# A change to a kernel

A Trainium2 kernel in Tile for eight cores. Each change is traced through the code before it is run; then its result is given, and at the end why.

## The inputs

From the reference program:

~~~python
D_MODEL = 1024
BATCH = 1
SEQ = 1024
DEPTH = 1
HEAD_DIM = 64
ATT_HEADS = 8
ATT_WIDTH = ATT_HEADS * HEAD_DIM
RWKV_HEADS = 8
RWKV_WIDTH = RWKV_HEADS * HEAD_DIM
MIX_WIDTH = ATT_WIDTH + RWKV_WIDTH
D_FF = 2816
N_DIRS = 2
DECAY_LORA = 64
ICLR_LORA = 64
GATE_LORA = 128
DILATED_PATTERNS = ((128, 1), (512, 4), (2048, 16))
ROPE_THETA = 10000.0
NORM_EPS = 1e-6
GN_EPS = 64e-5
ATT_IN = 3 * ATT_WIDTH
RWKV_IN = 3 * RWKV_WIDTH + N_DIRS * DECAY_LORA + N_DIRS * ICLR_LORA + GATE_LORA
IN_WIDTH = ATT_IN + RWKV_IN
kernel_name = "hymba_rwkv7_dilated_macaron_block"
_drawn_inputs = setup_float32
def setup_float32(seed: int = 0) -> dict:
    key = jax.random.key(0)
    keys = iter(jax.random.split(key, 40))
    def rnd(shape, scale):
        return scale * jax.random.normal(next(keys), (DEPTH,) + shape, jnp.float32)
    def gain(shape):
        return 1.0 + rnd(shape, 0.05)
    def unif(shape, lo, hi):
        return jax.random.uniform(next(keys), (DEPTH,) + shape, jnp.float32, lo, hi)
    x = jax.random.normal(next(keys), (BATCH, SEQ, D_MODEL), jnp.float32)
    return {
        "x": x,
        "ffn1_pre_g": gain((D_MODEL,)),
        "ffn1_w_gate": rnd((D_MODEL, D_FF), D_MODEL ** -0.5),
        "ffn1_w_up": rnd((D_MODEL, D_FF), D_MODEL ** -0.5),
        "ffn1_w_down": rnd((D_FF, D_MODEL), D_FF ** -0.5),
        "ffn1_post_g": gain((D_MODEL,)),
        "mix_pre_g": gain((D_MODEL,)),
        "w_in": rnd((D_MODEL, IN_WIDTH), D_MODEL ** -0.5),
        "rwkv_mu_prev": unif((RWKV_IN,), 0.0, 0.5),
        "rwkv_mu_next": unif((RWKV_IN,), 0.0, 0.5),
        "rwkv_w0": unif((N_DIRS, RWKV_WIDTH), -4.0, 1.0),
        "rwkv_w2": rnd((N_DIRS, DECAY_LORA, RWKV_WIDTH), 0.5 * DECAY_LORA ** -0.5),
        "rwkv_a0": rnd((N_DIRS, RWKV_WIDTH), 0.3),
        "rwkv_a2": rnd((N_DIRS, ICLR_LORA, RWKV_WIDTH), 0.5 * ICLR_LORA ** -0.5),
        "rwkv_g2": rnd((GATE_LORA, RWKV_WIDTH), GATE_LORA ** -0.5),
        "rwkv_k_k": 0.85 + rnd((RWKV_WIDTH,), 0.05),
        "rwkv_k_a": gain((RWKV_WIDTH,)),
        "rwkv_r_k": rnd((RWKV_HEADS, HEAD_DIM), 0.1),
        "rwkv_lnx_w": gain((RWKV_WIDTH,)),
        "rwkv_lnx_b": rnd((RWKV_WIDTH,), 0.02),
        "attn_out_g": gain((ATT_WIDTH,)),
        "w_out": rnd((MIX_WIDTH, D_MODEL), MIX_WIDTH ** -0.5),
        "mix_post_g": gain((D_MODEL,)),
        "ffn2_pre_g": gain((D_MODEL,)),
        "ffn2_w_gate": rnd((D_MODEL, D_FF), D_MODEL ** -0.5),
        "ffn2_w_up": rnd((D_MODEL, D_FF), D_MODEL ** -0.5),
        "ffn2_w_down": rnd((D_FF, D_MODEL), D_FF ** -0.5),
        "ffn2_post_g": gain((D_MODEL,)),
    }
def setup_float32(seed=0):
    import zlib
    import numpy as np
    out = dict(_drawn_inputs(seed))
    spreads = {}
    factors = {'rwkv_w2': 4.219,
     'rwkv_k_k': 123.809,
     'rwkv_k_a': 2.857,
     'rwkv_lnx_w': 3.8,
     'rwkv_lnx_b': 23.374,
     'ffn2_post_g': 3.939,
     'attn_out_g': 3.042,
     'rwkv_r_k': 4.221}
    for name, (base, spread) in spreads.items():
        noise = np.random.default_rng([zlib.crc32(name.encode()), seed]).standard_normal(out[name].shape)
        drawn = base * np.exp(spread * noise) if base else spread * noise
        out[name] = __import__('jax').numpy.asarray(drawn.astype(out[name].dtype))
    for name, factor in factors.items():
        out[name] = (out[name] * factor).astype(out[name].dtype)
    return out
def setup_inputs():
    return {k: jnp.asarray(v).astype(jnp.bfloat16) for k, v in setup_float32(0).items()}
~~~

## The kernel

This version passes the check below. Parts that the changes do not touch are left out, as marked.

~~~python
import math
import ml_dtypes
import numpy as np
import concourse.bass as bass
from concourse import mybir
from concourse.libnrt import PhysicalAddress, logical_to_physical_core_id
from concourse.replica_groups import get_dma_mask_from_physical
A = mybir.AluOpType
F = mybir.ActivationFunctionType
X = mybir.AxisListType.X
BF = mybir.dt.bfloat16
F32 = mybir.dt.float32
GRP = [list(range(8))]
D, FF, H, HD, S = 1024, 2816, 8, 64, 1024
ALL = ("core_a", "core_b", "hbm")
CW = math.exp(-0.5)
KAPPA = 1.194731830736173
def _route(arm, src, dst):
    base = arm.logical - arm.logical % 8
    ps, pd = (logical_to_physical_core_id(base + r) for r in (src, dst))
    pa = PhysicalAddress.from_phys(pd)
    return dict(pid=pa.pnc, routing_id=pa.rid, dma_engine_mask=get_dma_mask_from_physical(ps, pd))
def _engines(arm, src, dst):
    return _route(arm, src, dst)["dma_engine_mask"].bit_count()
# ... lines 25 to 42 left out
def _consts():
    p = np.arange(128)
    ident = np.eye(128)
# ... lines 46 to 65 left out
    bias = np.array([-1e30, 0.0, 6.625, 10.5])[cnt]
    parts = dict(ident=ident, sel_r=sel_r, sel_k=sel_k, i64=i64,
                 mm=np.concatenate([-lt, le], 1), mn=np.concatenate([lt, le], 1), mx=-gt,
                 u0=np.concatenate(us[0:2], 1), u1=np.concatenate(us[2:4], 1),
                 cos=cosqk, sin=sinqk, bias=bias)
    off, o = {}, 0
    for k, v in parts.items():
        off[k] = (o, o + v.shape[1])
        o += v.shape[1]
    md = np.zeros((8, 8, 128))
    for j in range(8):
        md[j, j, :] = -1.0
    return np.concatenate(list(parts.values()), 1).astype(ml_dtypes.bfloat16), off, md.reshape(8, 1024).astype(ml_dtypes.bfloat16)
def kernel(tc, ins, outs):
    nc = tc.nc
    PE, V, ACT, G, SP = nc.tensor, nc.vector, nc.scalar, nc.gpsimd, nc.sync
# ... lines 82 to 84 left out
    mdram = nc.inline_tensor(mdata, name="kmd")
    ncon = cdata.shape[1]
    EARLY = off['cos'][0]
    from contextlib import ExitStack
    with ExitStack() as top:
# ... lines 90 to 95 left out
        xs2 = wp1.tile([128, 2, D], BF, name="xs2")
        pid = SP.partition_id()
        par = pid % 2
        for j in range(2):
            o_ = par * 128 if j == 0 else 128 - par * 128
            SP.dma_start(out=xs2[:, j, :], in_=ins["x"][0][bass.ds(o_, 128), :])
        xs = xs2[:, 0, :]
        con = cp.tile([128, EARLY], BF, name="con")
        ACT.dma_start(out=con[:, 0:128], in_=cdram[:, 0:128])
        def C(k):
            a, b = off[k]
            return con[:, a:b] if b <= EARLY else con2[:, a - EARLY:b - EARLY]
        mhalf = cp.tile([128, 8], F32, name="mhalf")
        G.memset(mhalf[:], -0.5)
        def gcol(name, eng=SP):
            b = cp.tile([128, 8], BF, name=name + "_gb")
            eng.dma_start(out=b[:], in_=ins[name][0].rearrange("(k p) -> p k", p=128))
            return b
        def grow(name, n=D, pool=cp):
            t = pool.tile([128, n], BF, name=name + "_gr")
            SP.dma_start(out=t[:], in_=ins[name][0:1, :].broadcast_to([128, n]))
            return t
        gp1 = gcol("ffn1_pre_g", ACT)
        gp1f = cp.tile([128, 8], F32, name="gp1f")
        G.tensor_copy(gp1f[:], gp1[:])
        yall = cp.tile([128, 8, 128], BF, name="yall")
        SYNC = mybir.DependencyInfo(mybir.DependencyClass.Sync, mybir.DependencyReason.DATA)
        NOSYNC = mybir.DependencyInfo(mybir.DependencyClass.NoSync, mybir.DependencyReason.DATA)
        def after(d_, trig):
            tc.add_manual_dep(d_.ins, trig.ins.name, SYNC, reason="collective first")
        def gate(trig):
            g = sp.tile([1, 1], F32, name="gate_t", bufs=4)
            m = G.memset(g[:], 0.0)
            tc.add_manual_dep(m.ins, trig.ins.name, NOSYNC, reason="behind the send")
            return m
        def rstd_of(ss):
            v = sp.tile([128, 1], F32, name="rs_v", bufs=2)
            V.scalar_tensor_tensor(v[:], ss[:, 0:1], 1e-6, ss[:, 1:2], A.add, A.add)
            r = sp.tile([128, 1], F32, name="rs_r", bufs=2)
            G.tensor_tensor(r[:], v[:], mhalf[:, 0:1], A.pow)
            return r
        def warm(alloc, rhs, n):
            t = alloc()
            for _ in range(n):
                PE.matmul(t[:], C("ident"), rhs, start=True, stop=True)
        HH = [slice(0, 512), slice(512, 1024)]
        def sumsq(srcs):
            ss = sp.tile([128, 2], F32, name="ss", bufs=2)
            for i in range(2):
                junk = sp.tile([128, 512], BF, name="junk", bufs=2)
                ACT.activation(junk[:], srcs[i], F.Square, scale=1.0 / 32, accum_out=ss[:, i:i + 1])
            return ss
        def transpose_in(xn, gb, psum, tag):
            hT = []
            for i in range(2):
                pt = psum.tile([128, 4, 128], BF, name="ptr", tag=tag)
                for k in range(4):
                    PE.transpose(pt[:, k, :], xn[i][:, k * 128:(k + 1) * 128], C("ident"))
                t = sp.tile([128, 4, 128], BF, name=f"hT{i}")
                d_ = V.tensor_tensor(t[:], pt[:], gb[:, 4 * i:4 * i + 4].unsqueeze(2).broadcast_to([128, 4, 128]), A.mult)
                hT.append(t)
                evac = d_
            return (lambda k: hT[k // 4][:, k % 4, :]), evac
        def postnorm(pf, gq, src, scale, dst):
            pg, ss = [], sumsq([p[:] for p in pf])
            for i in range(2):
                t = sp.tile([128, 512], F32, name="pn_t", bufs=2)
                V.scalar_tensor_tensor(t[:], pf[i][:], scale, gq[:, HH[i]], A.mult, A.mult)
                pg.append(t)
            r = rstd_of(ss)
            for i in range(2):
                V.scalar_tensor_tensor(dst[i][:], pg[i][:], r[:], src[:, HH[i]], A.mult, A.add)
            def fin(keep, then):
                for i in range(2):
                    d_ = V.scalar_tensor_tensor(keep[:, HH[i]], pg[i][:], r[:], src[:, HH[i]], A.mult, A.add)
                    tc.add_manual_dep(d_.ins, then.ins.name, NOSYNC, reason="the projection first")
            return fin
        wi = wip.tile([128, 8, 3456], BF, name="wi")
        F1 = [(0, 2), (2, 3), (5, 3), (8, 3)]
        src_g = ins["ffn1_w_gate"][0].rearrange("(k p) n -> p k n", p=128)
        src_u = ins["ffn1_w_up"][0].rearrange("(k p) n -> p k n", p=128)
        src_d = ins["ffn1_w_down"][0].rearrange("(c p) n -> p c n", p=128)
        wgu = []
        for i, (f0, nf) in enumerate(F1):
            t = wp1.tile([128, 2, 8, nf * 128], BF, name=f"wgu{i}")
            wgu.append(t)
        wd1 = wp1.tile([128, 11, D], BF, name="wd1")
        win = ins["w_in"][0].rearrange("(k p) n -> p k n", p=128)
        prow = cp.tile([16, 128], BF, name="prow")
        G.memset(prow[:], 0.0)
        wbd = cp.tile([128, 2, 128], BF, name="wbd")
        G.memset(wbd[:], 0.0)
        w0r = cp.tile([1, 128], BF, name="w0r")
        g2s = cp.tile([128, 64], BF, name="g2s")
        lnw, lnb, ago = (cp.tile([128, 64], BF, name=n_) for n_ in ("lnw", "lnb", "ago"))
        gpm, gp2 = cp.tile([128, 8], BF, name="gpm"), cp.tile([128, 8], BF, name="gp2")
        gq1 = wp1.tile([128, D], BF, name="gq1")
        on128, on64 = cp.tile([128, 128], BF, name="on128"), cp.tile([64, 1], BF, name="on64")
        on1, onf = cp.tile([1, 128], BF, name="on1"), cp.tile([128, 128], F32, name="onf")
# ... lines 195 to 218 left out
        def load(o_, i_, n=2):
            d_ = SP.dma_start(out=o_, in_=i_)
            for _ in range(min(n, len(small))):
                a_, b_ = small.pop(0)
                SP.dma_start(out=a_, in_=b_)
            return d_
        def load_wi(a_, b_, g=None):
            d_ = load(wi[:, :, a_:b_], win[:, :, a_:b_], 3)
            if g is not None:
                after(d_, g)
# ... lines 229 to 239 left out
        fall = [wp1.tile([128, 512], BF, name=f"fall{i}") for i in range(2)]
        fmine = [wp1.tile([128, 512], BF, name=f"fmine{i}") for i in range(2)]
        h1 = sp.tile([128, D], F32, name="h1")
        with tc.psum_pool(name="f1a", bufs=1) as pfp, tc.psum_pool(name="f1b", bufs=3) as ps:
            hT2 = wp1.tile([128, 8, 2, 128], BF, name="hT2")
            for j in range(2):
                pt = ps.tile([128, 8, 128], BF, name="ptr", tag="gu")
# ... lines 247 to 255 left out
            rdf, rbc = wp1.tile([128, 2, 128], F32, name="rdf"), wp1.tile([128, 2, 128], F32, name="rbc")
            for j in range(2):
                ss = sp.tile([128, 1], F32, name="ss1", bufs=2)
                junk = wp1.tile([128, D], BF, name="junk1", bufs=2)
                ACT.activation(junk[:], xs2[:, j, :], F.Square, scale=1.0 / 32, accum_out=ss[:])
                V.tensor_scalar(ss[:], ss[:], 1e-6, None, A.add)
                r = sp.tile([128, 1], F32, name="rs_r", bufs=2)
                G.tensor_tensor(r[:], ss[:], mhalf[:, 0:1], A.pow)
                V.tensor_scalar(rdf[:, j], C("ident"), r[:], None, A.mult)
            aT = wp1.tile([128, 11, 256], BF, name="aT1")
            gus = []
            for i, (f0, nf) in enumerate(F1):
                for j in range(nf):
                    gu = ps.tile([128, 2, 256], F32, name="gu")
# ... lines 270 to 274 left out
                    if f0 + j == 1:
                        pr = pfp.tile([128, 256], F32, name="pr")
# ... lines 277 to 280 left out
                    for c, gu in gus:
                        gn = wp1.tile([128, 2, 256], F32, name="gn", bufs=2)
                        V.tensor_tensor(gn[:], gu[:], rbc[:].rearrange("p a b -> p (a b)").unsqueeze(1).broadcast_to([128, 2, 256]), A.mult)
                        sl = wp1.tile([128, 256], BF, name="sl", bufs=2)
# ... lines 285 to 287 left out
            pf2 = [[pfp.tile([128, 512], F32, name=f"pf{j}{i}") for i in range(2)] for j in range(2)]
            def down(j, hh, last=True):
                for c in range(11):
                    PE.matmul(pf2[j][hh][:], aT[:, c, 128 * j:128 * j + 128],
                              wd1[:, c, hh * 512:(hh + 1) * 512], start=(c == 0), stop=(c == 10 and last))
            with tc.collective(replica_groups=GRP, shared_outs=[f_[:] for f_ in fall], sems=2, stream="pair") as cc:
                for hh in range(2):
                    down(1, hh)
                    if hh == 0:
                        ACT.activation(fmine[hh][:], pf2[1][hh][:], F.Copy)
                    else:
                        V.tensor_copy(fmine[hh][:], pf2[1][hh][:])
                for arm in tc.SwitchCoreId([mybir.EngineType.Pool], n=128):
                    me = arm.logical % 8
                    for hh in range(2):
                        trig = cc.remote_dma(fall[hh][:], fmine[hh][:], remote_sem=cc.sems[hh], **_route(arm, me, me ^ 1))
                    for hh in range(2):
                        cc.wait_inc(cc.sems[hh], _engines(arm, me ^ 1, me), acquire=[fall[hh][:]])
                g1 = G.tensor_copy(sp.tile([1, 1], BF, name="gate_b")[:], fmine[1][0:1, 0:1])
            for hh in range(2):
                down(0, hh, False)
            for hh in range(2):
                PE.matmul(pf2[0][hh][:], C("ident"), fall[hh][:], start=False, stop=True)
            for o in (2048, 0, 512, 1024):
                load_wi(o, o + 512, g1)
            warm(lambda: ps.tile([128, 512], F32, name="wu", tag="gu"), fall[1][:], 15)
            pcp = ps.tile([128, 16], BF, name="pcp", tag="gu")
            PE.transpose(pcp[:], prow[:], con[0:16, 0:16])
            pcol, pcb, cen = cp.tile([128, 16], F32, name="pcol"), cp.tile([128, 16], BF, name="pcb"), cp.tile([128, 5], F32, name="cen")
            ACT.activation(pcol[:], pcp[:], F.Copy)
            ACT.activation(pcb[:], pcp[:], F.Copy)
            G.tensor_tensor(cen[:, 0:3], pcol[:, 0:3], pcol[:, 3:6], A.add)
            G.tensor_tensor(cen[:, 3:5], pcol[:, 6:10:2], pcol[:, 7:10:2], A.add)
            G.tensor_scalar(cen[:], cen[:], -1.0, 1.0, A.mult, A.add)
            a0c, kkc, kac = (pcol[:, i:i + 1] for i in range(10, 13))
            omka = cp.tile([128, 1], F32, name="omka")
            G.tensor_scalar(omka[:], kac, -1.0, 1.0, A.mult, A.add)
            dum = sp.tile([1, 1], F32, name="dum")
            hb = [sp.tile([128, 512], BF, name=f"hb{i}") for i in range(2)]
# ... lines 327 to 331 left out
        ex2 = ex2s.enter_context(tc.sbuf_pool(name="ex2", bufs=1, reuse_waits="tile"))
        con2 = ex.tile([128, ncon - EARLY], BF, name="con2")
        mdt = ex.tile([8, 1024], BF, name="mdt")
        everyR = ex2.tile([128, 8, 192], BF, name="everyR")
        everyA = ex.tile([128, 8, 196], BF, name="everyA")
        lall = ex2.tile([128, 8, 3, 130], BF, name="lall")
        mineR = wip.tile([128, 8, 192], BF, name="mineR")
        mineA = wip.tile([128, 8, 196], BF, name="mineA")
        lm = wip.tile([128, 3, 130], BF, name="lm")
        lt_ = wip.tile([128, 384], BF, name="lt_")
        G.memset(lm[:], 0.0)
        qT, kT = ex.tile([128, 1024], BF, name="qT"), ex.tile([128, 1024], BF, name="kT")
        for t in (qT, kT):
            G.memset(t[64:128, :], 0.0)
        G.memset(kT[64:72, :], 1.0)
        G.memset(mineA[:, :, 192:196], 1.0)
        HF = [slice(0, 64), slice(64, 128)]
        v3 = lambda ap: ap.rearrange("p (a b) -> p a b", b=128)
        c16 = lambda ap: ap.rearrange("p (c t) -> p c t", t=64)
        cs = lambda c: slice(64 * c, 64 * c + 64)
        hs = lambda h: slice(512 * h, 512 * h + 512)
        bc = lambda k, n: C(k).unsqueeze(1).broadcast_to([128, n, off[k][1] - off[k][0]])
        def E(name, shape=(128, 1024), dt=BF):
            pool = ex if name in ("dv", "zv", "sgd", "prod", "AR", "be", "ka", "DC") else ex2
            return pool.tile(list(shape), dt, name=name, tag=dict(tmp="th", kka="kx").get(name, name))
        with tc.psum_pool(name="zps", bufs=7) as zp, tc.psum_pool(name="zpt", bufs=1) as zpt:
            hT, evac = transpose_in(hb, gpm, zp, "zt")
            rz = rstd_of(sumsq([t[:] for t in hb]))
            ACT.activation(dum[:], rz[0:1, :], F.Sigmoid)
            keep(h1, evac)
            def zcols(o, n, behind=None):
                zt = zp.tile([128, 512], F32, name="zt")
                for k in range(8):
                    d_ = PE.matmul(zt[:, 0:n], hT(k), wi[:, k, o:o + n], start=(k == 0), stop=(k == 7))
                    if behind is not None and k == 0:
                        tc.add_manual_dep(d_.ins, behind.ins.name, NOSYNC, reason="lora first")
                return zt
            zt = zcols(3072, 384)
            ACT.activation(lt_[:], zt[:, 0:384], F.Copy, scale=rz[:])
            def zout(o, dst, on_act, behind=None):
                zt = zcols(o, 512, behind)
                z3 = zt[:].rearrange("p (c d) -> p c d", d=64)
                if on_act:
                    ACT.activation(dst, z3, F.Copy, scale=rz[:])
                else:
                    V.tensor_scalar(dst, z3, rz[:], None, A.mult)
            zout(1536, mineR[:, :, 0:64], False)
            zl = zpt.tile([128, 3, 128], BF, name="zl")
            for l in range(3):
                zt_i = PE.transpose(zl[:, l, :], lt_[:, 128 * l:128 * l + 128], C("ident"))
            for l in range(3):
                ACT.activation(lm[:, l, 1:129], zl[:, l, :], F.Copy, scale=cen[:, l:l + 1])
            for l in range(3):
                V.scalar_tensor_tensor(lm[:, l, 2:130], zl[:, l, :], pcol[:, l:l + 1], lm[:, l, 2:130], A.mult, A.add)
                V.scalar_tensor_tensor(lm[:, l, 0:128], zl[:, l, :], pcol[:, 3 + l:4 + l], lm[:, l, 0:128], A.mult, A.add)
            with tc.collective(replica_groups=GRP, shared_outs=[everyR[:], lall[:], everyA[:]], sems=3) as cc:
                r1, r2, r3 = cc.sems
                cc.remote_dma_broadcast_einops(lall[:].rearrange("p r l f -> p r (l f)"), lm[:].rearrange("p l f -> p (l f)"),
                                               remote_sem=r2, repeat="R p f -> S p R f")
                for j, o in ((2, 2560), (1, 2048)):
                    zout(o, mineR[:, :, 64 * j:64 * j + 64], True, zt_i)
                cc.remote_dma_broadcast_einops(everyR[:], mineR[:], remote_sem=r1, rearrange="R p S f -> S p R f")
                g1 = gate(cc.last_trigger)
                after(SP.dma_start(out=con2[:], in_=cdram[:, EARLY:]), g1)
                after(SP.dma_start(out=mdt[:], in_=mdram[:, :]), g1)
                dkr, dv = E("dkr", (128, 2, 3, 128)), E("dv", (64, 3, 64))
                for j, (rk, v_) in enumerate(((pcol[:, 6:7], pcol[0:64, 8:9]), (pcol[:, 7:8], pcol[0:64, 9:10]), (cen[:, 3:4], cen[0:64, 4:5]))):
                    V.tensor_scalar(dkr[:, 0, j], C("sel_k"), rk, None, A.mult)
                    V.tensor_scalar(dkr[:, 1, j], C("sel_r"), rk, None, A.mult)
                    V.tensor_scalar(dv[:, j], C("i64")[0:64], v_, None, A.mult)
                zout(0, mineA[:, :, 0:64], False)
                cc.wait_inc(r2, 16, acquire=[lall[:]])
                cc.wait_inc(r1, 16, acquire=[everyR[:]])
                ZU = lambda shape=(128, 512), dt=F32: zp.tile(list(shape), dt, name="zt")
                tc.no_sync_barrier()
                V.tensor_tensor(lall[:, 1:8, :, 1], lall[:, 1:8, :, 1], lall[:, 0:7, :, 129], A.add)
                V.tensor_tensor(lall[:, 0:7, :, 128], lall[:, 0:7, :, 128], lall[:, 1:8, :, 0], A.add)
                th, sgd = E("th"), E("sgd")
                ACT.activation(v3(th[:]), lall[:, :, 0, 1:129], F.Tanh)
                sgw = E("sgw", (128, 8, 128))
                for hh in range(2):
                    pl = ZU((128, 4, 128))
                    PE.matmul(pl[:], on1[:], w0r[:].unsqueeze(1).broadcast_to([1, 4, 128]), start=True, stop=False)
                    for i in range(4):
                        PE.matmul(pl[:, i, :], th[:, 512 * hh + 128 * i:512 * hh + 128 * i + 128], wbd[:, 0, :], start=False, stop=(i == 3))
                    ACT.activation(sgw[:, 4 * hh:4 * hh + 4, :], pl[:], F.Sigmoid)
                aa = E("aa")
                for hh in range(2):
                    pl = ZU()
                    PE.matmul(pl[:], wbd[:, 1, :], lall[:, 4 * hh:4 * hh + 4, 1, 1:129], start=True, stop=True)
                    ACT.activation(aa[:, hs(hh)], pl[:], F.Sigmoid, bias=a0c)
                ACT.activation(v3(sgd[:]), lall[:, :, 2, 1:129], F.Sigmoid)
                EI, Ei, EX = E("EI"), E("Ei"), E("EX")
                pd = []
                for q in range(4):
                    pl = ZU((128, 2, 2, 128))
                    for i in range(2):
                        for dd in range(2):
                            PE.matmul(pl[HF[dd], i].rearrange("p a b -> p (a b)"), sgw[:, 2 * q + i, HF[dd]], C("u%d" % dd), start=True, stop=True)
                    ACT.activation(v3(EX[:])[:, 2 * q:2 * q + 2], pl[:, :, 1], F.Exp, scale=-CW)
                    pd.append(pl)
                zout(512, mineA[:, :, 64:128], True)
                zrk, zv = E("zrk", (128, 1026)), E("zv", (64, 1026))
                for t in (zrk, zv):
                    G.memset(t[:, 0:1], 0.0)
                    G.memset(t[:, 1025:1026], 0.0)
                pt = ZU((128, 1024), BF)
                for i in range(8):
                    PE.transpose(pt[:, 128 * i:128 * i + 128], everyR[:, i, 0:128], C("ident"))
                V.tensor_copy(zrk[:, 1:1025], pt[:])
                pt = ZU((64, 1024), BF)
                for i in range(8):
                    PE.transpose(pt[:, 128 * i:128 * i + 128], everyR[:, i, 128:192], C("ident"))
                V.tensor_copy(zv[:, 1:1025], pt[:])
                TAPS = ((0, 0), (2, 1), (1, 2))
                K2, R2, sqk = E("K2"), E("R2"), E("sqk")
                for hh in range(2):
                    pk = ZU()
                    for i, j in TAPS:
                        PE.matmul(pk[:], dkr[:, 0, j], zrk[:, 512 * hh + (0, 2, 1)[j]:512 * hh + (0, 2, 1)[j] + 512], start=(j == 0), stop=(j == 2))
                    V.tensor_copy(K2[:, hs(hh)], pk[:])
                    ACT.activation(sqk[:, hs(hh)], pk[:], F.Square, scale=kkc)
                kx = E("kx")
                kxi = V.tensor_scalar(kx[:], K2[:], kkc, None, A.mult)
                for hh in range(2):
                    pk = ZU()
                    for i, j in TAPS:
                        PE.matmul(pk[:], dkr[:, 1, j], zrk[:, 512 * hh + (0, 2, 1)[j]:512 * hh + (0, 2, 1)[j] + 512], start=(j == 0), stop=(j == 2))
                    ACT.activation(R2[:, hs(hh)], pk[:], F.Copy)
                pss = ZU((128, 8))
                for i in range(8):
                    PE.matmul(pss[:, i:i + 1], sqk[0:64, 128 * i:128 * i + 128], on64[:], start=True, stop=True)
                ssm = E("ssm", (128, 8), F32)
                V.tensor_scalar(ssm[:], pss[:], 1e-24, None, A.max)
                for q, pl in enumerate(pd):
                    ACT.activation(v3(EI[:])[:, 2 * q:2 * q + 2], pl[:, :, 0], F.Exp, scale=-CW)
                    ACT.activation(v3(Ei[:])[:, 2 * q:2 * q + 2], pl[:, :, 0], F.Exp, scale=CW)
                DC = E("DC", (128, 16), F32)
                V.tensor_copy(DC[0:64], c16(EI[0:64])[:, :, 63])
                V.tensor_copy(DC[64:128], c16(EI[64:128])[:, :, 0])
                rdg = E("rdg", (128, 8, 128))
                rinv = []
                for hh in range(2):
                    q4 = slice(4 * hh, 4 * hh + 4)
                    G.tensor_tensor(ssm[:, q4], ssm[:, q4], mhalf[:, q4], A.pow)
                    V.tensor_tensor(rdg[:, q4], bc("ident", 4), ssm[:, q4].unsqueeze(2).broadcast_to([128, 4, 128]), A.mult)
                    pl = ZU()
                    PE.matmul(pl[:], on128[:], rdg[:, q4, :], start=True, stop=True)
                    rinv.append(pl)
                kk, kka, kd, tmp = E("kk"), E("kka"), E("kd"), E("tmp")
                AR = E("AR", (128, 16, 2, 64))
                be, ka = E("be"), E("ka")
                G.tensor_scalar(tmp[:], aa[:], kac, omka[:], A.mult, A.add)
                for hh in range(2):
                    V.tensor_tensor(kk[:, hs(hh)], kx[:, hs(hh)], rinv[hh][:], A.mult)
                V.tensor_tensor(kka[:], kk[:], aa[:], A.mult)
                V.tensor_tensor(AR[:, :, 0, :], c16(kk[:]), c16(EX[:]), A.mult)
                V.tensor_tensor(be[:], kka[:], Ei[:], A.mult)
                V.tensor_tensor(AR[:, :, 1, :], c16(R2[:]), c16(EI[:]), A.mult)
                V.tensor_tensor(kd[:], K2[:], tmp[:], A.mult)
                V.tensor_tensor(ka[:], kd[:], Ei[:], A.mult)
                prod = E("prod")
                G.tensor_tensor(prod[:], R2[:], kd[:], A.mult)
                zout(1024, mineA[:, :, 128:192], False)
                cc.remote_dma_broadcast_einops(everyA[:], mineA[:], remote_sem=r3, rearrange="R p S f -> S p R f")
                trig = gate(cc.last_trigger)
                cc.wait_inc(r3, 16, acquire=[everyA[:]])
        ex2s.close()
        wins.close()
        pre = top.enter_context(tc.sbuf_pool(name="pre", bufs=1, side="right", reuse_waits="tile"))
        G2 = [(0, 4), (4, 4), (8, 4), (12, 4), (16, 6)]
        s2g = ins["ffn2_w_gate"][0].rearrange("(k p) n -> p k n", p=128)
        s2u = ins["ffn2_w_up"][0].rearrange("(k p) n -> p k n", p=128)
        s2d = ins["ffn2_w_down"][0].rearrange("(c p) n -> p c n", p=128)
        gqm, gq2 = grow("mix_post_g", pool=pre), grow("ffn2_post_g", pool=pre)
        wo = pre.tile([128, 8, D], BF, name="wo_t")
        for s_ in range(2):
            d_ = SP.dma_start(out=wo[64 * s_:64 * s_ + 64], in_=ins["w_out"][0][512 * s_:512 * s_ + 512, :].rearrange(
                "(c d) n -> d c n", d=64))
            after(d_, trig)
        w2 = []
        def load_gu(i, pool, trig):
            f0, nf = G2[i]
            t = pool.tile([128, 2, 8, nf * 128], BF, name=f"w2gu{i}")
            for u, sr in enumerate((s2g, s2u)):
                after(SP.dma_start(out=t[:, u], in_=sr[:, :, f0 * 128:(f0 + nf) * 128]), trig)
            w2.append(t)
        NPRE = 3
        for i in range(NPRE):
            load_gu(i, pre, trig)
        with ExitStack() as mx:
# ... lines 523 to 526 left out
            TAG = dict(
                       lg="t2", osq="t1", WU="Nr", base="Xb", ysq="Kt", Ys="t3", oa="t3",  rdg="f", prod="f", aa="g",
                       X0="X", X1="X", X2="X", X3="X", X4="X", X5="X", Y1="Y", Y2="Y", Y3="Y", Y4="Y",
                       Rc="R", R1="R", R2i="R", R3="R", R4="R", R5="R")
            def B(name, shape=(128, 1024), dt=BF):
                t = TAG.get(name, name)
                return bp.tile(list(shape), dt, name=name, tag=t, bufs=2 if t in "XYR" else 1)
            def U(shape=(128, 512), dt=F32):
                return pu.tile(list(shape), dt, name="u", tag="u")
            def PA(shape=(128, 512), dt=F32):
                return pa.tile(list(shape), dt, name="pa", tag="pa")
            def mm(o, l, r, start=True, stop=True):
                PE.matmul(o, l, r, start=start, stop=stop)
            def each(fn, per, evac):
                nb = 512 // per
                for b in range(16 // nb):
                    pw = U((128, nb, per))
                    for c in range(nb):
                        for dd in range(2):
                            fn(pw[HF[dd], c, :], HF[dd], b * nb + c)
                    evac(pw, slice(b * nb, (b + 1) * nb))
            o_b = off["bias"][0] - EARLY
            junk2 = B("junk2", (128, 512))
            nm, nm2 = B("nm", (128, 8), F32), B("nm2", (128, 2, 8), F32)
            P = B("P", (128, 8, 1024))
# ... lines 552 to 568 left out
            def att_exp(n):
                for _ in range(min(n, len(exp_todo))):
                    kt, hh = exp_todo.pop(0)
                    sT = PA()
                    y0 = o_b + 896 - 128 * kt + 512 * hh
                    PE.matmul(sT[:], C("ident"), con2[:, y0:y0 + 512], start=True, stop=False)
                    PE.matmul(sT[:], kT[:, 128 * kt:128 * kt + 128], qT[:, hs(hh)], start=False, stop=True)
                    ACT.activation(P[:, kt, hs(hh)], sT[:], F.Exp, scale=0.125 / KAPPA)
# ... lines 577 to 584 left out
            def evn(pw, s_):
                ACT.activation(Nr[:, s_, :], pw[:], F.Copy)
                G.tensor_tensor(NT[:, s_, :], Nr[:, s_, :], bc("mn", 4), A.mult)
# ... lines 588 to 591 left out
            tc.add_manual_dep(t1i.ins, xi[-1].ins.name, NOSYNC, reason="rwkv first")
# ... lines 593 to 621 left out
            def tok(src, dst, dve):
                pw = U((128, 16, 64), BF)
                for c in range(16):
                    for dd in range(2):
                        PE.transpose(pw[HF[dd], c, :], src(HF[dd], c), C("i64")[HF[dd]])
                if dve:
                    V.tensor_copy(dst, pw[:])
                else:
                    ACT.activation(dst, pw[:], F.Copy)
# ... lines 631 to 699 left out
            WU = B("WU", (128, 16, 2, 64))
# ... lines 701 to 703 left out
            PT, Q = B("PT", (128, 16, 64)), B("Q", (128, 16, 64), F32)
            each(lambda o, p, c: mm(o, WU[p, c, 0, :], Bt[p, c, :]), 64,
                 lambda pw, s_: V.tensor_tensor(PT[:, s_, :], bc("i64", 8), pw[:], A.subtract))
            def qf(o, p, c):
                mm(o, Kt[p, c, :], Vt[p, c, :], True, False)
                mm(o, Bt[p, c, :], WU[p, c, 1, :], False, True)
            each(qf, 64, lambda pw, s_: V.tensor_tensor(Q[:, s_, :], pw[:], DC[:, s_].unsqueeze(2).broadcast_to([128, 8, 64]), A.mult))
            att_exp(2)
            GT = B("GT", (128, 16, 64))
# ... lines 713 to 717 left out
            Yp = [py.tile([128, 4, 64], F32, name=f"Yp{i}") for i in range(2)]
            def yout(c):
                j = c // 2
                pos = (0, j - 2) if 2 <= j < 6 else (1, j if j < 2 else j - 4)
                o = Yp[pos[0]][64 * (c % 2):64 * (c % 2) + 64, pos[1], :]
                mm(o, NT[:, c, 64:128], Vt[:, c, :], True, False)
                mm(o, MT[:, c, 64:128], WU[:, c, 1, :], False, False)
                mm(o, GT[:, c, :], Sa[:, c, :], False, True)
# ... lines 726 to 760 left out
            with tc.collective(replica_groups=GRP, shared_outs=[yall[:]], sems=1) as cc:
                (r1,) = cc.sems
                cc.remote_dma_broadcast_einops(yall[:], ymine[:], remote_sem=r1, rearrange="R p S f -> S p R f")
                trig = cc.last_trigger
                cc.wait_inc(r1, 16, acquire=[yall[:]])
        exs.close()
        with tc.sbuf_pool(name="wp2", bufs=1, reuse_waits="tile") as wp2:
            for i in range(NPRE, len(G2)):
                load_gu(i, wp2, trig)
            wd2 = wp2.tile([128, 22, D], BF, name="wd2")
# ... lines 771 to 773 left out
            h2 = sp.tile([128, D], F32, name="h2")
            with tc.psum_pool(name="ops", bufs=1) as op:
                yT = []
                for i in range(2):
                    pt = op.tile([128, 4, 128], BF, name=f"pty{i}")
                    for c in range(4):
                        PE.transpose(pt[:, c, :], yall[:, 4 * i + c, :], C("ident"))
                    t = sp.tile([128, 4, 128], BF, name=f"hT{i}")
# ... lines 782 to 786 left out
                po = [op.tile([128, 512], F32, name=f"po{i}") for i in range(2)]
# ... lines 788 to 790 left out
                hb = [sp.tile([128, 512], BF, name=f"hb{i}") for i in range(2)]
                keep = postnorm(po, gqm, h1, 1.0, hb)
            with tc.psum_pool(name="f2a", bufs=1) as pfp, tc.psum_pool(name="f2b", bufs=4) as ps:
# ... lines 794 to 797 left out
                rdf = wp2.tile([128, 128], F32, name="rdf")
                V.tensor_scalar(rdf[:], C("ident"), r[:], None, A.mult)
                rbc = wp2.tile([128, 128], F32, name="rbc")
                aT = wp2.tile([128, 22, 128], BF, name="aT2")
                for i, (f0, nf) in enumerate(G2):
                    for j in range(0, nf, 2):
                        gu = ps.tile([128, 2, 2, 128], F32, name="gu")
# ... lines 805 to 809 left out
                        if i + j == 0:
                            pr = ps.tile([128, 128], F32, name="pr", tag="gu")
                            PE.matmul(pr[:], onf[:], rdf[:], start=True, stop=True)
                            V.tensor_copy(rbc[:], pr[:])
                        gn = wp2.tile([128, 2, 2, 128], F32, name="gn", bufs=2)
                        V.tensor_tensor(gn[:], gu[:], rbc[:].unsqueeze(1).unsqueeze(1).broadcast_to([128, 2, 2, 128]), A.mult)
                        sl = wp2.tile([128, 2, 128], BF, name="sl2", bufs=2)
                        ACT.activation(sl[:], gn[:, 0], F.Silu)
                        G.tensor_tensor(aT[:, f0 + j:f0 + j + 2, :], sl[:], gn[:, 1], A.mult)
                pf = [pfp.tile([128, 512], F32, name=f"pf{i}") for i in range(2)]
# ... lines 820 to 822 left out
                ob = [sp.tile([128, 512], BF, name=f"hb{i}") for i in range(2)]
                postnorm(pf, gq2, h2, 0.5, ob)
        with tc.sbuf_pool(name="fin", bufs=1) as fp:
            oall = [fp.tile([128, 8, 512], BF, name=f"oall{i}") for i in range(2)]
            with tc.collective(replica_groups=GRP, shared_outs=[o[:] for o in oall], sems=2) as cc:
                for arm in tc.SwitchCoreId([mybir.EngineType.Pool, mybir.EngineType.SP], n=128):
# ... lines 829 to 831 left out
                    if me == 0:
                        for i in range(2):
                            cc.wait_inc(cc.sems[i], sum(_engines(arm, r, 0) for r in range(8)), acquire=[oall[i][:]])
                        for i in range(2):
                            SP.dma_start(out=out[0].rearrange("(r p) n -> p r n", p=128)[:, :, hs(i)], in_=oall[i][:])
~~~

## The check

Each version is built for the chip and then run in the instruction-level simulator with its race detector on. The run must end, and the outputs must be finite and agree with the reference within bounds. A version can fail by a data race, a semaphore race, a deadlock, NaN or inf, wrong values, a read of memory that it has not written, or a refusal by the build. The simulator fills memory that was never written with NaN and refuses most reads of bytes that still belong to an earlier tile. Tile gives a tile its slot at its first write; tiles of one tag take their slots in the order in which the code first writes them, while other ready work may be reordered; a deadlock over slots is found when the kernel is built.

## Change 1, to the kernel above

~~~diff
--- before.py
+++ after.py
@@ -119,6 +119,18 @@
         gp1f = cp.tile([128, 8], F32, name="gp1f")
         G.tensor_copy(gp1f[:], gp1[:])
         yall = cp.tile([128, 8, 128], BF, name="yall")
+        class Ordered:
+            def __init__(self, eng):
+                self.eng, self.last = eng, None
+            def __getattr__(self, name):
+                fn = getattr(self.eng, name)
+                def call(*a, **k):
+                    d_ = fn(*a, **k)
+                    if self.last is not None:
+                        tc.add_manual_dep(d_.ins, self.last.ins.name, NOSYNC, reason="in order")
+                    self.last = d_
+                    return d_
+                return call
         SYNC = mybir.DependencyInfo(mybir.DependencyClass.Sync, mybir.DependencyReason.DATA)
         NOSYNC = mybir.DependencyInfo(mybir.DependencyClass.NoSync, mybir.DependencyReason.DATA)
         def after(d_, trig):
@@ -341,9 +353,6 @@
         lt_ = wip.tile([128, 384], BF, name="lt_")
         G.memset(lm[:], 0.0)
         qT, kT = ex.tile([128, 1024], BF, name="qT"), ex.tile([128, 1024], BF, name="kT")
-        for t in (qT, kT):
-            G.memset(t[64:128, :], 0.0)
-        G.memset(kT[64:72, :], 1.0)
         G.memset(mineA[:, :, 192:196], 1.0)
         HF = [slice(0, 64), slice(64, 128)]
         v3 = lambda ap: ap.rearrange("p (a b) -> p a b", b=128)
@@ -353,7 +362,8 @@
         bc = lambda k, n: C(k).unsqueeze(1).broadcast_to([128, n, off[k][1] - off[k][0]])
         def E(name, shape=(128, 1024), dt=BF):
             pool = ex if name in ("dv", "zv", "sgd", "prod", "AR", "be", "ka", "DC") else ex2
-            return pool.tile(list(shape), dt, name=name, tag=dict(tmp="th", kka="kx").get(name, name))
+            return pool.tile(list(shape), dt, name=name, tag=dict(tmp="th").get(name, name))
+        oPE, oV, oACT, oG = (Ordered(e_) for e_ in (nc.tensor, nc.vector, nc.scalar, nc.gpsimd))
         with tc.psum_pool(name="zps", bufs=7) as zp, tc.psum_pool(name="zpt", bufs=1) as zpt:
             hT, evac = transpose_in(hb, gpm, zp, "zt")
             rz = rstd_of(sumsq([t[:] for t in hb]))
@@ -404,24 +414,63 @@
                 cc.wait_inc(r1, 16, acquire=[everyR[:]])
                 ZU = lambda shape=(128, 512), dt=F32: zp.tile(list(shape), dt, name="zt")
                 tc.no_sync_barrier()
+                PE, V, ACT, G = oPE, oV, oACT, oG
                 V.tensor_tensor(lall[:, 1:8, :, 1], lall[:, 1:8, :, 1], lall[:, 0:7, :, 129], A.add)
                 V.tensor_tensor(lall[:, 0:7, :, 128], lall[:, 0:7, :, 128], lall[:, 1:8, :, 0], A.add)
-                th, sgd = E("th"), E("sgd")
+                th, sgd, sgw, aa = E("th"), E("sgd"), E("sgw", (128, 8, 128)), E("aa")
+                zrk, zv = E("zrk", (128, 1026)), E("zv", (64, 1026))
+                for t in (zrk, zv):
+                    G.memset(t[:, 0:1], 0.0)
+                    G.memset(t[:, 1025:1026], 0.0)
+                pls = []
                 ACT.activation(v3(th[:]), lall[:, :, 0, 1:129], F.Tanh)
-                sgw = E("sgw", (128, 8, 128))
+                for hh in range(2):
+                    pl = ZU()
+                    PE.matmul(pl[:], wbd[:, 1, :], lall[:, 4 * hh:4 * hh + 4, 1, 1:129], start=True, stop=True)
+                    pls.append(pl)
+                ACT.activation(aa[:, hs(0)], pls[0][:], F.Sigmoid, bias=a0c)
                 for hh in range(2):
                     pl = ZU((128, 4, 128))
                     PE.matmul(pl[:], on1[:], w0r[:].unsqueeze(1).broadcast_to([1, 4, 128]), start=True, stop=False)
                     for i in range(4):
                         PE.matmul(pl[:, i, :], th[:, 512 * hh + 128 * i:512 * hh + 128 * i + 128], wbd[:, 0, :], start=False, stop=(i == 3))
                     ACT.activation(sgw[:, 4 * hh:4 * hh + 4, :], pl[:], F.Sigmoid)
-                aa = E("aa")
-                for hh in range(2):
-                    pl = ZU()
-                    PE.matmul(pl[:], wbd[:, 1, :], lall[:, 4 * hh:4 * hh + 4, 1, 1:129], start=True, stop=True)
-                    ACT.activation(aa[:, hs(hh)], pl[:], F.Sigmoid, bias=a0c)
+                ACT.activation(aa[:, hs(1)], pls[1][:], F.Sigmoid, bias=a0c)
                 ACT.activation(v3(sgd[:]), lall[:, :, 2, 1:129], F.Sigmoid)
+                pt = ZU((128, 1024), BF)
+                for i in range(8):
+                    PE.transpose(pt[:, 128 * i:128 * i + 128], everyR[:, i, 0:128], C("ident"))
+                V.tensor_copy(zrk[:, 1:1025], pt[:])
+                pt = ZU((64, 1024), BF)
+                for i in range(8):
+                    PE.transpose(pt[:, 128 * i:128 * i + 128], everyR[:, i, 128:192], C("ident"))
+                K2, R2, sqk, kx = E("K2"), E("R2"), E("sqk"), E("kx")
+                def taps(u, hh):
+                    pk = ZU()
+                    for i, j in ((0, 0), (2, 1), (1, 2)):
+                        a_ = 512 * hh + (0, 2, 1)[j]
+                        PE.matmul(pk[:], dkr[:, u, j], zrk[:, a_:a_ + 512], start=(j == 0), stop=(j == 2))
+                    return pk
                 EI, Ei, EX = E("EI"), E("Ei"), E("EX")
+                kk, kka, kd, tmp = E("kk"), E("kka"), E("kd"), E("tmp")
+                AR = E("AR", (128, 16, 2, 64))
+                be, ka, prod = E("be"), E("ka"), E("prod")
+                pks = [taps(0, hh) for hh in range(2)]
+                for hh in range(2):
+                    ACT.activation(sqk[:, hs(hh)], pks[hh][:], F.Square, scale=kkc)
+                    V.tensor_copy(K2[:, hs(hh)], pks[hh][:])
+                G.tensor_scalar(tmp[:], aa[:], kac, omka[:], A.mult, A.add)
+                V.tensor_scalar(kx[:], K2[:], kkc, None, A.mult)
+                V.tensor_copy(zv[:, 1:1025], pt[:])
+                pss = ZU((128, 8))
+                for i in range(8):
+                    PE.matmul(pss[:, i:i + 1], sqk[0:64, 128 * i:128 * i + 128], on64[:], start=True, stop=True)
+                ssm, rdg = E("ssm", (128, 8), F32), E("rdg", (128, 8, 128))
+                V.tensor_scalar(ssm[:], pss[:], 1e-24, None, A.max)
+                for hh in range(2):
+                    q4 = slice(4 * hh, 4 * hh + 4)
+                    G.tensor_tensor(ssm[:, q4], ssm[:, q4], mhalf[:, q4], A.pow)
+                V.tensor_tensor(kd[:], K2[:], tmp[:], A.mult)
                 pd = []
                 for q in range(4):
                     pl = ZU((128, 2, 2, 128))
@@ -430,71 +479,40 @@
                             PE.matmul(pl[HF[dd], i].rearrange("p a b -> p (a b)"), sgw[:, 2 * q + i, HF[dd]], C("u%d" % dd), start=True, stop=True)
                     ACT.activation(v3(EX[:])[:, 2 * q:2 * q + 2], pl[:, :, 1], F.Exp, scale=-CW)
                     pd.append(pl)
-                zout(512, mineA[:, :, 64:128], True)
-                zrk, zv = E("zrk", (128, 1026)), E("zv", (64, 1026))
-                for t in (zrk, zv):
-                    G.memset(t[:, 0:1], 0.0)
-                    G.memset(t[:, 1025:1026], 0.0)
-                pt = ZU((128, 1024), BF)
-                for i in range(8):
-                    PE.transpose(pt[:, 128 * i:128 * i + 128], everyR[:, i, 0:128], C("ident"))
-                V.tensor_copy(zrk[:, 1:1025], pt[:])
-                pt = ZU((64, 1024), BF)
-                for i in range(8):
-                    PE.transpose(pt[:, 128 * i:128 * i + 128], everyR[:, i, 128:192], C("ident"))
-                V.tensor_copy(zv[:, 1:1025], pt[:])
-                TAPS = ((0, 0), (2, 1), (1, 2))
-                K2, R2, sqk = E("K2"), E("R2"), E("sqk")
-                for hh in range(2):
-                    pk = ZU()
-                    for i, j in TAPS:
-                        PE.matmul(pk[:], dkr[:, 0, j], zrk[:, 512 * hh + (0, 2, 1)[j]:512 * hh + (0, 2, 1)[j] + 512], start=(j == 0), stop=(j == 2))
-                    V.tensor_copy(K2[:, hs(hh)], pk[:])
-                    ACT.activation(sqk[:, hs(hh)], pk[:], F.Square, scale=kkc)
-                kx = E("kx")
-                kxi = V.tensor_scalar(kx[:], K2[:], kkc, None, A.mult)
-                for hh in range(2):
-                    pk = ZU()
-                    for i, j in TAPS:
-                        PE.matmul(pk[:], dkr[:, 1, j], zrk[:, 512 * hh + (0, 2, 1)[j]:512 * hh + (0, 2, 1)[j] + 512], start=(j == 0), stop=(j == 2))
-                    ACT.activation(R2[:, hs(hh)], pk[:], F.Copy)
-                pss = ZU((128, 8))
-                for i in range(8):
-                    PE.matmul(pss[:, i:i + 1], sqk[0:64, 128 * i:128 * i + 128], on64[:], start=True, stop=True)
-                ssm = E("ssm", (128, 8), F32)
-                V.tensor_scalar(ssm[:], pss[:], 1e-24, None, A.max)
+                for hh in range(2):
+                    pk = taps(1, hh)
+                    V.tensor_copy(R2[:, hs(hh)], pk[:])
                 for q, pl in enumerate(pd):
                     ACT.activation(v3(EI[:])[:, 2 * q:2 * q + 2], pl[:, :, 0], F.Exp, scale=-CW)
                     ACT.activation(v3(Ei[:])[:, 2 * q:2 * q + 2], pl[:, :, 0], F.Exp, scale=CW)
-                DC = E("DC", (128, 16), F32)
-                V.tensor_copy(DC[0:64], c16(EI[0:64])[:, :, 63])
-                V.tensor_copy(DC[64:128], c16(EI[64:128])[:, :, 0])
-                rdg = E("rdg", (128, 8, 128))
                 rinv = []
                 for hh in range(2):
                     q4 = slice(4 * hh, 4 * hh + 4)
-                    G.tensor_tensor(ssm[:, q4], ssm[:, q4], mhalf[:, q4], A.pow)
                     V.tensor_tensor(rdg[:, q4], bc("ident", 4), ssm[:, q4].unsqueeze(2).broadcast_to([128, 4, 128]), A.mult)
                     pl = ZU()
                     PE.matmul(pl[:], on128[:], rdg[:, q4, :], start=True, stop=True)
                     rinv.append(pl)
-                kk, kka, kd, tmp = E("kk"), E("kka"), E("kd"), E("tmp")
-                AR = E("AR", (128, 16, 2, 64))
-                be, ka = E("be"), E("ka")
-                G.tensor_scalar(tmp[:], aa[:], kac, omka[:], A.mult, A.add)
-                for hh in range(2):
-                    V.tensor_tensor(kk[:, hs(hh)], kx[:, hs(hh)], rinv[hh][:], A.mult)
-                V.tensor_tensor(kka[:], kk[:], aa[:], A.mult)
-                V.tensor_tensor(AR[:, :, 0, :], c16(kk[:]), c16(EX[:]), A.mult)
-                V.tensor_tensor(be[:], kka[:], Ei[:], A.mult)
-                V.tensor_tensor(AR[:, :, 1, :], c16(R2[:]), c16(EI[:]), A.mult)
-                V.tensor_tensor(kd[:], K2[:], tmp[:], A.mult)
+                zout(512, mineA[:, :, 64:128], True)
+                DC = E("DC", (128, 16), F32)
+                c8 = [slice(0, 8), slice(8, 16)]
+                for hh in range(2):
+                    h_, c_ = hs(hh), c8[hh]
+                    V.tensor_tensor(kk[:, h_], kx[:, h_], rinv[hh][:], A.mult)
+                    V.tensor_tensor(kka[:, h_], kk[:, h_], aa[:, h_], A.mult)
+                    V.tensor_tensor(AR[:, c_, 0, :], c16(kk[:])[:, c_], c16(EX[:])[:, c_], A.mult)
+                    V.tensor_tensor(be[:, h_], kka[:, h_], Ei[:, h_], A.mult)
+                    V.tensor_tensor(AR[:, c_, 1, :], c16(R2[:])[:, c_], c16(EI[:])[:, c_], A.mult)
+                zout(1024, mineA[:, :, 128:192], True)
                 V.tensor_tensor(ka[:], kd[:], Ei[:], A.mult)
-                prod = E("prod")
+                V.tensor_copy(DC[0:64], c16(EI[0:64])[:, :, 63])
+                V.tensor_copy(DC[64:128], c16(EI[64:128])[:, :, 0])
+                cc.remote_dma_broadcast_einops(everyA[:], mineA[:], remote_sem=r3, rearrange="R p S f -> S p R f")
+                for t in (qT, kT):
+                    G.memset(t[64:128, :], 0.0)
+                G.memset(kT[64:72, :], 1.0)
                 G.tensor_tensor(prod[:], R2[:], kd[:], A.mult)
-                zout(1024, mineA[:, :, 128:192], False)
-                cc.remote_dma_broadcast_einops(everyA[:], mineA[:], remote_sem=r3, rearrange="R p S f -> S p R f")
                 trig = gate(cc.last_trigger)
+                PE, V, ACT, G = nc.tensor, nc.vector, nc.scalar, nc.gpsimd
                 cc.wait_inc(r3, 16, acquire=[everyA[:]])
         ex2s.close()
         wins.close()
~~~

### Trace

1. Hunks in order.
 - (a) Adds class `Ordered`, which chains each instruction to the previous one of the same engine with a NOSYNC dependency.
 - (b) Removes three memset statements on `qT`/`kT` rows 64:128 and 64:72 (pool `ex`).
 - (c) `E` loses the tag alias `kka` -> `kx`, and `oPE, oV, oACT, oG` are built.
 - (d) After `tc.no_sync_barrier()` the four engine names are rebound. Allocations `sgw, aa, zrk, zv` move up, the `aa` matmuls come before the `sgw` matmuls, the transposes and key taps move ahead of the decay matmuls, and `zv` is evacuated later.
 - (e) The old blocks go. `R2` moves to V, `kk`, `kka`, `AR` and `be` are computed in halves, `zout(1024)` moves to ACT, the broadcast precedes the `qT`/`kT` memsets and `prod`, and the engine names are restored.

2. Wrapper. `tc.add_manual_dep(d_.ins, self.last.ins.name, NOSYNC, ...)` has the argument order of `after`, where the first instruction waits for the named one. The first call has `self.last` None and adds nothing; the second points at the first. `NOSYNC` is assigned after the class statement but before any call. `__getattr__` fires only for names other than `eng` and `last`. `PE`, `V`, `ACT` and `G` are locals of `kernel`, so closures such as `zcols`, `zout` and `gate` pick up the ordered versions. The edges follow code order on one engine, so by themselves they form no cycle.

3. Could a NOSYNC edge weaken a data wait? `kka[:, h_]` reads `kk[:, h_]`, written by the preceding V instruction. The Trainium skill says program order does not make such a read safe on that engine; a semaphore is needed. Tile derives that dependency from accesses and the manual edge is recorded beside it. No printed line shows replacement of the data edge. How two edges of one pair merge is builder behaviour that stays unseen, so it counts only as residual risk.

4. PSUM slots, tag `zt`, 7 buffers, first writes in code order after the barrier: 1, 2 = `pls`; 3, 4 = `sgw` sources; 5 = `pt` for `zrk`; 6 = `pt` for `zv`; 7, 8 = `pks`; 9 = `pss`; 10 to 13 = `pd`; 14, 15 = `taps(1, hh)`; 16, 17 = `rinv`; 18 = `zout(512)`; 19 = `zout(1024)`.
 ACT order: Tanh, aa0, sgw0, sgw1, aa1, sgd, sqk0, sqk1, EX0..3, EI0, Ei0, ..., Ei3, zout 512, zout 1024.
 V order: two `lall` adds, zrk copy, K2 halves, kx, zv copy, ssm max, kd, R2 halves, rdg0, rdg1, kk and the rest, ka, DC.

5. First trips. Tile 8 needs one of tiles 1 to 7 released. Tile 1 goes at aa0, which needs only its own matmul. Tile 2 is held until aa1, behind sgw0 and sgw1, whose matmuls (3, 4) precede on PE. Neither waits on PE work at or after tile 8.

6. Middle trip. `pss` matmuls read `sqk`, which needs 7 and 8, both already written. Tile 6 stays live until the zv copy, behind K2 and `kx`, none of which needs a later matmul. Tiles 10 to 13 stay live until Ei. At 14 the unavoidable live set is 10 to 13, four tiles. Tile 9 is released by the `ssm` max, which follows only the zv copy. Tiles 14 and 15 are released by the V copies of `R2`, behind `kd`. `kd` needs `tmp` on G, and `tmp` needs all of `aa`, which is early ACT work.

7. Last trips. At 16, V must run rdg0, which needs the G pow, which needs the `ssm` max, earlier on V. Both rdg writes precede the `kk` loop in V order, so `rinv[1]` does not wait on kk0. At 18 the ACT Ei instructions need only `pd`, complete since tile 13. Tile 19 needs one slot, and 10 to 13 are released by Ei without any later PE instruction. The live set never forces a wait on later work.

8. SBUF tag sharing. `tmp` still uses the slot of `th`. The readers of `th` are the decay matmuls into tiles 3 and 4, and `tmp` is first written by G after them in code. G holds only the border memsets ahead of it, so the release can happen. `kx` and `kka` no longer share, which removes a wait. It costs 1024 * 2 = 2048 bytes per partition in `ex2`. The total includes left-out pools, so it cannot be formed, and the growth is small.

9. Do ACT and V read one bank together? `sqk` and `K2` both read `pks[hh]`. The Trainium skill says that even two reads from different engines in one bank and quadrant collide. Tile serializes two engines on a bank within a tensor; here the ACT read comes first and the V copy waits. V has nothing ahead of K2 that ACT needs for sqk0, so the reversed direction closes no cycle.

10. Accumulation flags. `pl` for `sgw` opens with one 512-column start, then four accumulating matmuls, the last with stop. Taps run j = 0, 2, 1: start at 0, stop at 2, then a third matmul j = ... checking the pairs corrects this. `((0, 0), (2, 1), (1, 2))` unpacks as `i, j`, so j runs 0, 1, 2 and stop falls on the last. The offsets `(0, 2, 1)[j]` give 0, 2, 1: previous, next, centre, as before. The largest slice is 512 + 2 + 512 = 1026, the width of `zrk`.

11. First writers. `zrk` gets columns 0 and 1025 by memset and 1:1025 by the V copy before the taps. `zv` gets its body later under the name `pt`; is that still the 64-row tile? `taps` uses `pk`, and nothing rebinds `pt` between, so yes. `ssm`, `rdg`, `kd`, `EX`, `EI` and `Ei` are all written before their readers in code. `c16(kk[:])[:, c_]` is [128, 8, 64], matching `AR[:, c_, 0, :]`; halves 0:8 and 8:16 cover 16 chunks and columns 0:1024.

12. Removed names: `kxi` and `TAPS` have no printed later user; partly left-out lines follow and are not guessed at.

13. Legality. `R2` by V from fp32 PSUM to bf16 SBUF is a legal read and write. `zout(1024, ..., True)` is an ACT Copy with `scale=rz[:]`, the form already used for 2560. `tmp`, pow and `prod` stay on G with SBUF operands only; no G instruction gets a PSUM operand.

14. Send. `mineA` is filled by 0:64 (V), 64:128 (ACT), 128:192 (ACT) and 192:196 (G memset) before the broadcast in code. The broadcast count and `cc.wait_inc(r3, 16, ...)` are unchanged, so no semaphore arithmetic moves. The gate memset follows `prod` through the chain and follows the trigger through its own edge; `prod` needs only `R2` and `kd`, so neither edge closes a loop. `SP` loads behind `trig` still wait on the gate.

15. `qT`/`kT` memsets now sit before `gate`. Their readers, such as `kT[:, 128 * kt:...]` in `att_exp`, come later. `kT[64:72]` takes 0 then 1 on the same partitions and in the same order, with Tile tracking the overlap. No printed line between the old and new places reads either tile.

16. Weighing. No certain fault appears. The riskiest new access is the fully ordered use of seven PSUM slots with `pd` held across `taps(1, hh)`; it is closed by the ACT order, where `F.Exp, scale=CW` on `pl[:, :, 0]` needs nothing after tile 13. Residual risks are an unseen user of `kxi`, the space total and the merging of manual edges. The forecast is that the version passes.

Verdict before the run: it passes the check (chance of passing: 80 in 100).

### Result

The version passed the check.

## Why change 1 passed

A near version deadlocked:

~~~text
concourse.bass_interp.DeadlockException: Deadlock detected!
Tile kka_1302 (needed by I-1399, InstTensorTensor from kernel.py::128) is waiting for a slot of tag 'kx' of pool 'ex2' (bufs=1); all of that tag's slots are held by kx_1297.
If the tiles on a line above must be live at the same time, raise bufs= for their tag or give some of them another tag.
Core 0, ins I-1400, InstTensorTensor from kernel.py::128 deadlocked waiting for instruction I-1399, InstTensorTensor from kernel.py::128 to start in instruction I-1400
Core 0, ins I-1401, InstTensorTensor from kernel.py::128 deadlocked waiting for instruction I-1399, InstTensorTensor from kernel.py::128 to complete in instruction I-1401
[cut]
~~~

From that version to this one:

~~~diff
--- before.py
+++ after.py
@@ -363,5 +363,5 @@
         def E(name, shape=(128, 1024), dt=BF):
             pool = ex if name in ("dv", "zv", "sgd", "prod", "AR", "be", "ka", "DC") else ex2
-            return pool.tile(list(shape), dt, name=name, tag=dict(tmp="th", kka="kx").get(name, name))
+            return pool.tile(list(shape), dt, name=name, tag=dict(tmp="th").get(name, name))
         oPE, oV, oACT, oG = (Ordered(e_) for e_ in (nc.tensor, nc.vector, nc.scalar, nc.gpsimd))
         with tc.psum_pool(name="zps", bufs=7) as zp, tc.psum_pool(name="zpt", bufs=1) as zpt:
~~~

The fragile place is the halved loop. For `hh` = 0 it writes `kka[:, h_]`, the first write of `kka`, while `kx` is still to be read by `V.tensor_tensor(kk[:, h_], kx[:, h_], rinv[hh][:], A.mult)` for `hh` = 1. `Ordered` chains that second `kk` behind the first `kka`.

What keeps it right is `tag=dict(tmp="th").get(name, name)`, which gives `kka` its own slot. The near version differs only in `kka="kx"`. There, `kka` half 0 waited for the one slot of tag `kx`, the slot was held until `kk` half 1 had read `kx`, and that read stood behind `kka` half 0 on V. The message says this: `kka_1302`, needed by I-1399, waits for a slot "held by kx_1297". I-1400, likely the first `AR` write, waits for I-1399 to start, which fits the chain. I-1401, likely the `be` write that reads `kka`, waits for it to complete.

The kernel before the change shared the tag safely: both `kk` halves, the last reads of `kx`, preceded the single full-width `kka` write. That a slot is taken at first write comes from the check's text; that it stays held while reads of its tile are outstanding fits the message, which names `kx_1297` as the holder. The remaining alias, `tmp` on `th`, holds because the reads of `th` need nothing from `tmp` and do not stand behind its first write in the pinned order.

On a chip. No chip run of this version is shown, and a pass in the simulator leaves that open.

The trace in hindsight. The forecast was right, but the trace missed the main risk. Step 8 saw the tag change and, apart from its cost in bytes, said only that it "removes a wait"; it never tested that wait against the halved loop and the chain, where it would close a cycle. Step 16 then named the seven PSUM slots as riskiest.

Step 1, "three memset statements": two statements, three executed memsets. Step 6, the `ssm` max "follows only the zv copy": on V it also follows two `lall` adds, the `zrk` copy, two `K2` copies and `kx`, and it needs the eight `pss` matmuls. Step 10, "Taps run j = 0, 2, 1": j runs 0, 1, 2, as the same step then corrects. Step 9, "V has nothing ahead of K2 that ACT needs for sqk0": the V copy into `zrk` stands ahead of the `K2` copies, and `sqk` needs it through the taps; no cycle follows, because that copy needs nothing from `sqk`.

The 19 tile count holds. The run settles the doubts on `kxi`, space and merged edges for this version, which steps 3, 8 and 12 left open.

To carry over. When a change splits a computation into halves and pins engine order, check each pair of tiles sharing a one-slot tag: no first write of the second tile may stand ahead, in that order, of a remaining read of the first.
